# A change to a kernel

A Trainium2 kernel in raw Bass. Each change is traced through the code before it is run; then its result is given, and at the end why.

## The inputs

From the reference program:

~~~python
D_MODEL = 1024
BATCH = 1
SEQ = 512
DEPTH = 1
D_INNER = 2 * D_MODEL
D_ATTN = D_INNER // 2
D_SSM = D_INNER - D_ATTN
SB_HEAD_DIM = 64
SB_HEADS = D_ATTN // SB_HEAD_DIM
SSM_HEAD_DIM = 64
SSM_HEADS = D_SSM // SSM_HEAD_DIM
SSM_GROUPS = 2
SSM_STATE = 128
CONV_WIDTH = 4
SSD_CHUNK = 128
Q_BLOCK = 128
NORM_EPS = 1e-6
D_XBC = D_SSM + 2 * SSM_GROUPS * SSM_STATE
D_PROJ = 4 * D_ATTN + D_XBC + SSM_HEADS + D_SSM
DT_MIN = 1e-3
DT_MAX = 1e-1
DEPTH_2 = 2
ROPE_THETA = 500000.0
D_FF = 4 * D_MODEL
N_EVEN = (DEPTH_2 + 1) // 2
N_ODD = DEPTH_2 // 2
A_HEADS = 8
A_HEAD_DIM = 64
A_WIDTH = A_HEADS * A_HEAD_DIM
A_ROT_DIM = A_HEAD_DIM // 4
IDX_HEADS = 16
IDX_DIM = 64
TOPK_MAX = 256
B_GROUPS = 8
B_GROUP_DIM = 64
B_WIDTH = B_GROUPS * B_GROUP_DIM
CONV_WIDTH_2 = 3
EVEN_COLS = (A_WIDTH, A_WIDTH, A_WIDTH,
             IDX_HEADS * IDX_DIM, IDX_DIM, IDX_HEADS,
             B_WIDTH, B_WIDTH, B_WIDTH)
EVEN_IN_WIDTH = sum(EVEN_COLS)
EVEN_OUT_WIDTH = A_WIDTH + B_WIDTH
def setup_inputs(seed=0):
    out = dict(first_inputs(seed))
    for name, value in second_inputs(seed + 1).items():
        if name != "x":
            out[name + "_2"] = value
    return out
def setup_inputs(seed=0):
    import zlib
    import numpy as np
    out = dict(_drawn_inputs(seed))
    spreads = {}
    factors = {'conv_b': 4.149,
     'norm_mix_post_2': 3.173,
     'norm_ffn_pre_2': 3.345,
     'norm_ffn_post_2': 3.465,
     'odd_q_norm_2': 8.0,
     'odd_kv_norm_2': 4.819}
    for name, (base, spread) in spreads.items():
        noise = np.random.default_rng([zlib.crc32(name.encode()), seed]).standard_normal(out[name].shape)
        drawn = base * np.exp(spread * noise) if base else spread * noise
        out[name] = jnp.asarray(drawn.astype(out[name].dtype))
    for name, factor in factors.items():
        out[name] = (out[name] * factor).astype(out[name].dtype)
    return out
~~~

## The kernel

This version passes the check below. Parts that the changes do not touch are left out, as marked.

~~~python
import math
from contextlib import ExitStack
import concourse.bass as bass
from concourse import mybir
F32 = mybir.dt.float32
F32R = mybir.dt.float32r
I32 = mybir.dt.int32
ACT = mybir.ActivationFunctionType
ALU = mybir.AluOpType
AX = mybir.AxisListType.X
P = 128
SEQ = 512
DM = 1024
TT = SEQ // P
KT = DM // P
UNIT = 2048
NEG = -1e30
DROPPED = -3e38
CHOSEN = -2e38
EPS = 1e-6
H1 = 16
HD = 64
GROUPS = 2
HG = H1 // GROUPS
XBC_T = 12
A_H = 8
TOPK = 128
C_H = 16
C_QK = 96
C_NOPE = 64
Q_RANK = 384
KV_RANK = 256
D_FF = 4096
THETA = 500000.0
N_PARAMS = 16
ROUNDER = 1.5 * 2.0 ** 23
TWO_PI = [6.28125, 1014 / 2.0 ** 19, 2 * math.pi - 6.28125 - 1014 / 2.0 ** 19]
PI_BELOW = 3.1415925
CLAMP = 20.0
IDX_AT = {1: 0, 2: 256, 3: 640}
def phase_table():
    def rounds(n):
        return [n] * 4, [n, n, n, 0]
# ... lines 44 to 60 left out
def transpose_table():
    rows = [("params", 2, 0), ("h", 8, 1), ("y_attn", 8, 1), ("scan", 10, 0), ("y_ssm", 8, 1), ("mix0", 8, 1),
            ("qi", 8, 0), ("ki", 1, 0), ("qk", 8, 0), ("attn", 4, 1), ("ffn0", 8, 1), ("mix1", 8, 1),
            ("cq", 3, 1), ("ckv", 2, 1), ("heads", 2 * C_H, 0), ("lat", 8, 1), ("ffn1", 8, 1)]
    n, split, table = 0, 0, {}
    for name, groups, is_split in rows:
        table[name] = (n, split)
        n += groups
        split += groups * is_split
    return table
def build_program(nc, x, c, w_ada, b_ada, norm_in_gain, w_in, conv_w, conv_b, dt_bias, a_log, d_skip,
# ... lines 72 to 75 left out
    PH = phase_table()
    TR = transpose_table()
    ctx = ExitStack()
    sems = {}
    def S(name):
        if name not in sems:
            sems[name] = ctx.enter_context(nc.semaphore(name))
        return sems[name]
    cursor = [(nc.sbuf_base + 63) // 64 * 64]
    def at(name, shape, dtype=F32, offset=None):
        size = 4
        for n in shape[1:]:
            size *= n
        if offset is None:
            offset = cursor[0]
            cursor[0] += (size + 31) // 32 * 32
        return nc.alloc_sbuf_tensor_at(name, shape, dtype, offset=offset)
# ... lines 93 to 98 left out
    ident = at("ident", [P, P])
# ... lines 100 to 106 left out
    mask_q = at("mask_q", [P, P], F32R)
# ... lines 108 to 125 left out
    KB = 1024
    def arena(name, shape, kb, dtype=F32):
        return at(name, shape, dtype, offset=A0 + int(kb * KB))
# ... lines 129 to 171 left out
    v2 = arena("v2", [P, TT, 512], 34.5)
# ... lines 173 to 177 left out
    qkt = arena("qkt", [P, KT, SEQ], 78)
    rt = arena("rt", [P, 4, TT * H1 * 8], 94)
    bias_q = arena("bias_q", [P, TT, SEQ], 0, F32R)
    pr = [arena("pr0", [P, 1280], 8), arena("pr1", [P, 1280], 13)]
    prt = [arena("prt0", [P, 1280], 18), arena("prt1", [P, 1280], 23)]
    mx = arena("mx", [P, 2, TT], 77.625)
    den = arena("den", [P, 2, TT], 77.75)
# ... lines 185 to 195 left out
    q_tm = arena("q_tm", [P, TT, C_H * C_QK], 27)
    k_tm = arena("k_tm", [P, TT, C_H, C_QK], 51)
    v3 = arena("v3", [P, TT, DM], 75)
    rtm = arena("rtm", [P, 4, TT * C_H * 16], 0)
    qth = [arena(f"qth{s}", [P, SEQ], 2 * s) for s in range(2)]
    kth = [arena(f"kth{s}", [P, SEQ], 4 + 2 * s) for s in range(2)]
    pr3 = [arena("pr30", [P, 1280], 8), arena("pr31", [P, 1280], 16)]
    prt3 = [arena("prt30", [P, 1280], 21), arena("prt31", [P, 1280], 91)]
    mx3 = arena("mx3", [P, 2, TT], 14)
    den3 = arena("den3", [P, 2, TT], 14.5)
    mix3 = arena("mix3", [P, TT, DM], 27)
    assert A0 + 102 * KB <= nc.sbuf_usable_end, (A0, nc.sbuf_usable_end)
    PDT = ctx.enter_context(nc.psum_tensor("PDT", [P, 4, SEQ], F32))
    PM = ctx.enter_context(nc.psum_tensor("PM", [P, 4, SEQ], F32))
    PD = [PDT[:, b, :] for b in range(4)]
    PX = [PM, PDT]
    C_C, C_CW, C_CB, C_SBG, C_SSG, C_MIX, C_FFN = 0, 8, 56, 68, 76, 84, 100
    C_QN, C_KN, C_CW2 = 0, 3, 5
    ROWS_A, ROWS_B = 116, 17
    SB_CHUNKS = [[(1, 0), (3, 384)], [(2, 0)], [(0, 0)]]
    SB_FIRST = [0, 512, 768]
    SB_WIDE = [512, 256, 512]
    SB_AT = {1: (0, 0), 3: (0, 384), 2: (1, 0), 0: (2, 0)}
    QB_AT = {3: (0, 0), 2: (1, 0), 0: (1, 384), 1: (2, 0)}
    QB_FIRST = {3: 0, 2: 512, 0: 896, 1: 1024}
    def kmajor(w):
        return w.rearrange("(k p) n -> p k n", p=P)
# ... lines 223 to 228 left out
    def wview(t, kn, n):
        return t[:, 0:kn * n].rearrange("p (k n) -> p k n", k=kn)
    def fl(ap):
        return ap.bitcast(F32)
    def loop(eng, n, body):
        if n == 1:
            body(0)
        else:
            with eng.Fori(0, n) as i:
                body(i)
    def dyn(t, i, b):
        return t[:, bass.ds(i * 4 + b, 1), :]
    def phase_done(eng, name):
        names = list(PH)
        after = PH[names[names.index(name) + 1]][1]
        for b in range(4):
            if after[b] > PH[name][1][b]:
                eng.wait_ge(S(f"bank_free{b}"), after[b])
    def full_wait(eng, name, b, r, unit):
        if b < 3:
            eng.wait_ge(S(f"bank_full{b}"), r + (PH[name][2][b] + 1))
        else:
            eng.wait_ge(S("w_used"), unit + 1)
# ... lines 252 to 254 left out
        def load(dst, src, sem="params"):
            sp.dma_start(dst, src).then_inc(S(sem), 16)
        def unit(u, par, kn, n, src):
            if not isinstance(u, int) or u >= 2:
                sp.wait_ge(S("w_split"), u - 1)
            sp.dma_start(wview(wraw[par], kn, n), src).then_inc(S(f"w_loaded{par}"), 16)
        def columns(name, w, n_chunks, c0, k0=0):
            u0 = PH[name][0]
            def body(i):
                cc = c0 + i * 512 if isinstance(i, int) else sp.snap(i * 512 + c0)
                for h in range(2):
                    par = (u0 + h) % 2
                    unit(i * 2 + (u0 + h), par, 4, 512,
                         w[:, k0 + 4 * h:k0 + 4 * h + 4, bass.ds(cc, 512)])
            loop(sp, n_chunks, body)
        def mlp(name, j):
            u0 = PH[name][0]
            def up(i, d):
                cc = i * 1024 + 512 * d if isinstance(i, int) else sp.snap(i * 1024 + 512 * d)
                return [w1_v[j][:, 4 * h:4 * h + 4, bass.ds(cc, 512)] for h in range(2)]
            def down(i, d):
                kk = i * 8 + 4 * d if isinstance(i, int) else sp.snap(i * 8 + 4 * d)
                return [w2_v[j][:, bass.ds(kk, 4), 512 * h:512 * h + 512] for h in range(2)]
            def four(i, first, srcs):
                for n, s in enumerate(srcs):
                    unit(i * 8 + (u0 + first + n), (u0 + first + n) % 2, 4, 512, s)
# ... lines 281 to 363 left out
    def _(pe):
        mm = nc.tensor.matmul
        def bank_wait(name, b, r):
            pe.wait_ge(S(f"bank_free{b}"), r + PH[name][1][b])
        def unit_wait(u):
            pe.wait_ge(S("w_split"), u + 1)
        def tm(bank, n, act, k0, ws, kn, nn, c0, start, stop, t):
            hi, lo = act
            wh, wl = wview(whi[ws], kn, nn), wview(wlo[ws], kn, nn)
            for k in range(kn):
                sth, stl = hi[:, k0 + k, t * P:t * P + P], lo[:, k0 + k, t * P:t * P + P]
                mm(bank, sth, wh[:, k, c0:c0 + n], start=start and k == 0, stop=False)
                mm(bank, sth, wl[:, k, c0:c0 + n], start=False, stop=False)
                last = mm(bank, stl, wh[:, k, c0:c0 + n], start=False, stop=stop and k == kn - 1)
            return last
        def fm(bank, act, k0, ws, f, start, stop):
            hi, lo = act
            wh, wl = wview(whi[ws], 4, 512), wview(wlo[ws], 4, 512)
            for k in range(4):
                sth, stl = wh[:, k, f * P:f * P + P], wl[:, k, f * P:f * P + P]
                mm(bank, sth, hi[:, k0 + k, :], start=start and k == 0, stop=False)
                mm(bank, sth, lo[:, k0 + k, :], start=False, stop=False)
                last = mm(bank, stl, hi[:, k0 + k, :], start=False, stop=stop and k == 3)
            return last
        def full(last, b):
            last.then_inc(S("w_used" if b == 3 else f"bank_full{b}"), 1)
# ... lines 390 to 404 left out
        def chunks(name, n, feature_major):
            loop(pe, n, lambda i: two_units(name, 0, i, i, 2, feature_major))
        def transposes(name, nk, src):
            for k in range(nk):
                n = TR[name][0] + k
                pe.wait_ge(S("tr_read"), max(TR[name][0], n - 3))
                for t in range(TT):
                    last = nc.tensor.transpose(PM[:, k % 4, t * P:t * P + P], src(t, k), ident[:, :])
                last.then_inc(S("tr_done"), 1)
        def transposed(name, nk):
            pe.wait_ge(S("tr_read"), TR[name][0] + nk)
        def mlp(name, layer):
            u0 = PH[name][0]
            def up(first, r, i):
                two_units(name, first, r, i, 8, True)
            def down(par, first, r, i, m):
                pe.wait_ge(S("hidden_ready"), m * 4 + (32 * layer + 4))
                for h in range(2):
                    unit_wait(i * 8 + (u0 + first + h))
                    for b in range(4):
                        bank_wait(name, b, r + h)
                        full(tm(PD[b], 512, (mh_hi[par], mh_lo[par]), 0, (u0 + first + h) % 2, 4, 512,
                                0, True, True, b), b)
# ... lines 428 to 437 left out
        pe.wait_ge(S("params_c"), 16)
        nc.tensor.transpose(PM[:, 3, 0:8], prm_a[0:8, :], ident[0:8, 0:8]).then_inc(S("tr_done"), 1)
        pe.wait_ge(S("c_split"), 1)
        def ada(name, j, first, chi, clo):
# ... lines 442 to 455 left out
        nc.tensor.transpose(PM[:, 2, 0:ROWS_A], prm_a[0:ROWS_A, :], ident[0:ROWS_A, 0:ROWS_A])
        nc.tensor.transpose(PM[:, 2, P:P + ROWS_B], prm_b[0:ROWS_B, :], ident[0:ROWS_B, 0:ROWS_B]).then_inc(S("tr_done"), 1)
        for j in range(1, 4):
            ada("ada_ss", j, 2 * j, chi, clo)
# ... lines 460 to 465 left out
        def sb_scores(h):
            p0, ft = HD * (h % 2), h // 2
            for n, blocks in enumerate(SB_CHUNKS):
                if h:
                    pe.wait_ge(S("sb_weights"), 3 * (h - 1) + n + 1)
                for m, (s, c0) in enumerate(blocks):
                    w = SEQ - s * P
                    mm(PM[:, n, c0:c0 + w], kt[p0:p0 + HD, ft, s * P:s * P + P], qt[p0:p0 + HD, ft, s * P:SEQ],
                       start=m == 0, stop=False, skip_group_check=True)
                    last = mm(PM[:, n, c0:c0 + P], identr[:, :], mask_t[:, :], start=False, stop=False,
                              skip_group_check=True)
                last.then_inc(S("sb_z"), 1)
# ... lines 478 to 492 left out
        def sb_values(h):
            if h >= 2:
                pe.wait_ge(S("sb_out"), h - 1)
            pe.wait_ge(S("sb_weights"), 3 * h + 3)
            for t in range(TT):
                for s in range(t + 1):
                    cj, cc = SB_AT[s]
                    a = SB_FIRST[cj] + cc + (t - s) * P
                    last = mm(PM[:, 3, (h % 2) * 256 + t * HD:(h % 2) * 256 + t * HD + HD], sb_w[:, a:a + P],
                              vo[:, s, h * HD:h * HD + HD], start=s == 0, stop=s == t)
            last.then_inc(S("sb_pv"), 1)
# ... lines 504 to 532 left out
        mm(PM[:, 3, 64:128], tri_gt[:, :], dts[:, 1, :], start=True, stop=True)
        mm(PM[:, 3, 128:192], ones[:, :], dts[:, 1, :], start=True, stop=True).then_inc(S("scan_cum"), 1)
        for g in range(GROUPS):
            for t in range(TT):
# ... lines 537 to 541 left out
        for t in range(TT):
            pe.wait_ge(S("ldm_made"), t + 1)
            for g in range(GROUPS):
# ... lines 545 to 551 left out
                if t:
# ... lines 553 to 555 left out
                    mm(PM[:, 3, :], xbc[:, 10 + g, t * P:t * P + P], hst[:, g * 512:g * 512 + 512],
                       start=True, stop=True).then_inc(S("scan_off"), 1)
                pe.wait_ge(S("scan_m"), n + 1)
                if n:
# ... lines 560 to 564 left out
                if t < TT - 1:
# ... lines 566 to 570 left out
                    mm(PM[:, 3, :], b_tm[:, t, g * P:g * P + P], xdte[:, g * 512:g * 512 + 512],
                       start=True, stop=True).then_inc(S("scan_st"), 1)
        pe.wait_ge(S("y_ssm_made"), TT)
        transposes("y_ssm", 8, lambda t, k: yt[:, t, k * P:k * P + P])
# ... lines 575 to 589 left out
        for h in range(H1):
            p0 = HD * (h % 2)
            for t in range(1, TT):
                if h:
                    pe.wait_ge(S("idx_relu"), 3 * (h - 1) + t)
                mm(PM[:, t - 1, 0:(t + 1) * P], qit[p0:p0 + HD, h // 2, t * P:t * P + P],
                   kit[p0:p0 + HD, 0:(t + 1) * P], start=True, stop=True).then_inc(S("idx_dots"), 1)
        chunks("qk2", 2, False)
        two_units("v2", 0, 0, 0, 2, False)
        chunks("gates", 3, True)
        pe.wait_ge(S("qk_roped"), 1)
        transposes("qk", 8, lambda t, k: qk_tm[:, t, k * P:k * P + P])
        transposed("qk", 8)
        def logits(base, h, q, k, bias, need):
            s = h % 2
            X = PX[s]
            for t in (3, 2, 0, 1):
                b, c0 = QB_AT[t]
                w = (t + 1) * P
                mm(X[:, b, c0:c0 + w], q(t), k(w), start=t != 0, stop=False, skip_group_check=True)
                bw = bias(t)
                last = mm(X[:, b, c0 + w - bw.shape[1]:c0 + w], identr[:, :], bw, start=False, stop=t != 2,
                          skip_group_check=True)
                if t != 2:
                    last.then_inc(S("att_logits"), 1)
        def probs_out(base, h, p, pt, v):
            s = h % 2
            X = PX[s]
            n = base + h
            pe.wait_ge(S("att_exps"), 4 * n + 4)
            at_block = 0
            for t in (3, 2, 0, 1):
                for j in range(t + 1):
                    last = nc.tensor.transpose(X[:, at_block // 4, (at_block % 4) * P:(at_block % 4) * P + P],
                                               p[s][:, QB_FIRST[t] + j * P:QB_FIRST[t] + j * P + P], ident[:, :])
                    at_block += 1
            last.then_inc(S("att_turned"), 1)
        def values(base, h, pt, v):
            s = h % 2
            n = base + h
            pe.wait_ge(S("att_pt"), 2 * n + 2)
            if n >= 2:
                pe.wait_ge(S("att_out"), n - 1)
            for t in range(TT):
                for j in range(t + 1):
                    a = QB_FIRST[t] + j * P
                    last = mm(PX[s][:, 3, t * HD:t * HD + HD], pt[s][:, a:a + P], v(j, h), start=j == 0, stop=j == t)
            last.then_inc(S("att_pv"), 1)
        def sparse_logits(h):
            if h >= 2:
                pe.wait_ge(S("att_pt"), 2 * (h - 1))
            p0, f = HD * (h % 2), h // 2
            logits(0, h, lambda t: qkt[p0:p0 + HD, f, t * P:t * P + P], lambda w: qkt[p0:p0 + HD, 4 + f, 0:w],
                   lambda t: bias_q[:, t, 0:(t + 1) * P] if t else mask_q[:, :], None)
        pe.wait_ge(S("bias_made"), 3)
        phase_done(pe, "gates")
        for h in range(A_H + 1):
            if h < A_H:
                sparse_logits(h)
            if h:
                probs_out(0, h - 1, pr, prt, None)
                values(0, h - 1, prt, lambda j, hh: v2[:, j, hh * HD:hh * HD + HD])
        pe.wait_ge(S("att_out"), A_H)
        transposes("attn", 4, lambda t, k: v2[:, t, k * P:k * P + P])
        transposed("attn", 4)
# ... lines 655 to 686 left out
                        full(last, t)
        pe.wait_ge(S("mla_roped"), 1)
        phase_done(pe, "ukv")
        def latent_logits(h):
            s = h % 2
            if h >= 2:
                pe.wait_ge(S("att_pt"), 2 * (A_H + h - 1))
            for m, src in enumerate((lambda t: q_tm[:, t, h * C_QK:h * C_QK + C_QK], lambda t: k_tm[:, t, h, :])):
                for t in range(TT):
                    last = nc.tensor.transpose(PX[s][0:C_QK, m, t * P:t * P + P], src(t), ident[:, :])
                last.then_inc(S("tr_done"), 1)
            pe.wait_ge(S("tr_read"), TR["heads"][0] + 2 * h + 2)
            logits(A_H, h, lambda t: qth[s][0:C_QK, t * P:t * P + P], lambda w: kth[s][0:C_QK, 0:w],
                   lambda t: mask_q[:, :], None)
        for h in range(C_H + 1):
            if h < C_H:
                latent_logits(h)
            if h:
                probs_out(A_H, h - 1, pr3, prt3, None)
                values(A_H, h - 1, prt3, lambda j, hh: v3[:, j, hh * HD:hh * HD + HD])
        pe.wait_ge(S("att_out"), A_H + C_H)
        transposes("lat", 8, lambda t, k: v3[:, t, k * P:k * P + P])
        transposed("lat", 8)
# ... lines 710 to 715 left out
    def _(act):
        def hi(i, base, stride):
            if isinstance(i, int) and i * stride + base >= PH["end"][0]:
                return
            act.wait_ge(S(f"w_loaded{base % 2}"), i * (8 * stride) + 16 * (base // 2 + 1))
            if base >= 2:
                act.wait_ge(S("w_used"), i * stride + (base - 1))
            nc.scalar.activation(whi[base % 2][:, :], wraw[base % 2][:, :], ACT.Copy).then_inc(S("w_hi"), 1)
        def rounds(name, n, dst=None, func=ACT.Copy, scale=1.0, unrolled=False):
            u0 = PH[name][0]
            def body(i):
                hi(i, u0 + 1, 2)
                hi(i, u0 + 2, 2)
                for b in range(4):
                    if dst is not None:
                        full_wait(act, name, b, i, i * 2 + (u0 + 1))
                        nc.scalar.activation(dst(i, b), PD[b], func, scale=scale).then_inc(S(f"bank_free{b}"), 1)
            if unrolled:
                for i in range(n):
                    body(i)
            else:
                loop(act, n, body)
        def split_tiles(name, nk, gain, k0, after):
            act.wait_ge(S("w_used"), PH[after][0])
            for k in range(nk):
                act.wait_ge(S("tr_done"), TR[name][0] + k + 1)
                nc.scalar.activation(hhi[:, k0 + k, :], PM[:, k % 4, :], ACT.Copy, scale=gain(k))\
                    .then_inc(S("tr_hi"), 1)
        def copy_tiles(name, nk, dst):
            for k in range(nk):
                act.wait_ge(S("tr_done"), TR[name][0] + k + 1)
                nc.scalar.activation(dst(k), PM[:, k % 4, :], ACT.Copy).then_inc(S("tr_read"), 1)
        def squares(s, src, sem, need, d=DM):
            for t in range(TT):
                if sem is not None:
                    act.wait_ge(S(sem), need(t))
                if t or s:
                    act.wait_ge(S("squares"), TT * s + t - 1)
                nc.scalar.activation(junk[:, t % 2, 0:d], src(t), ACT.Square, accum_out=stat[:, s, t:t + 1])\
                    .then_inc(S("squares"), 1)
        def mlp(name, layer):
# ... lines 757 to 761 left out
                def relu(b):
                    full_wait(act, name, b, r, i * 8 + (u0 + first + 1))
                    if b >= 2:
                        act.wait_ge(S("hidden_ready"), base + (b - 1))
                    nc.scalar.activation(mh_r[:, b % 2, :], PD[b], ACT.Relu).then_inc(S(f"bank_free{b}"), 1)
                def part(b):
                    act.wait_ge(S("hidden_sq"), base + (b + 1))
                    nc.scalar.activation(mh_hi[MPAR[first]][:, b, :], mh_r[:, b % 2, :], ACT.Copy)\
                        .then_inc(S("hidden_hi"), 1)
# ... lines 771 to 780 left out
            def down(first, i):
                hi(i, u0 + first + 1, 8)
                hi(i, u0 + first + 2, 8)
            MPAR = {0: 0, 2: 1, 6: 0}
# ... lines 785 to 793 left out
        hi(0, 0, 0)
        act.wait_ge(S("tr_done"), 1)
        nc.scalar.activation(cact[:, :], PM[:, 3, 0:8], ACT.Silu).then_inc(S("tr_read"), 1)
        act.wait_ge(S("tr_read"), 1)
        nc.scalar.activation(chi[:, :, :], cact[:, :].unsqueeze(2).to_broadcast([P, KT, P]), ACT.Copy)\
            .then_inc(S("c_hi"), 1)
# ... lines 800 to 804 left out
        nc.scalar.activation(sinall[:, :, :], ang[:, :, :], ACT.Sin).then_inc(S("sines"), 1)
        nc.scalar.activation(ang_s[:, :, :], ang[:, :, :], ACT.Sin, scale=0.5).then_inc(S("sines"), 1)
        split_tiles("h", 8, lambda k: 1.0, 0, "ada_ss")
        rounds("q", 2, lambda i, b: dyn(qt, i, b), scale=HD ** -0.5)
        rounds("k", 2, lambda i, b: dyn(kt, i, b))
        rounds("v", 2, lambda i, b: vo[:, b, bass.ds(i * 512, 512)])
        def sb_head(h):
            for n in range(3):
# ... lines 813 to 815 left out
                act.wait_ge(S("sb_exp"), 3 * h + n + 1)
                nc.scalar.activation(sb_l[:, a], sb_l[:, a], ACT.Ln, bias=1.0).then_inc(S("sb_ln"), 1)
            if h:
                act.wait_ge(S("sb_tail"), 3 * h)
            for n in range(3):
                a = slice(SB_FIRST[n], SB_FIRST[n] + SB_WIDE[n])
                act.wait_ge(S("sb_softplus"), 3 * h + n + 1)
                nc.scalar.activation(sb_hi[:, a], sb_l[:, a], ACT.Copy).then_inc(S("sb_high"), 1)
            if h:
                act.wait_ge(S("sb_pv"), h)
# ... lines 826 to 842 left out
        act.wait_ge(S("dt_exp"), 2)
        nc.scalar.activation(dts[:, 0, :], dts[:, 0, :], ACT.Ln, bias=1.0).then_inc(S("dt_ln"), 1)
        for u in range(1, 5):
            hi(0, PH["ada_g"][0] + u, 0)
# ... lines 847 to 886 left out
        rounds("v2", 1, lambda i, b: v2[:, b, :])
        act.wait_ge(S("idx_sum"), 3 * H1)
        rounds("gates", 3, lambda i, b: [gb[:, b, :], gc[:, b, 2:SEQ + 2], xi[:, b, :]][i], unrolled=True)
        copy_tiles("qk", 8, lambda k: qkt[:, k, :])
        act.wait_ge(S("w_used"), PH["wo2"][0])
        for f in range(4):
            act.wait_ge(S("conv2_out"), f + 1)
            nc.scalar.activation(hhi[:, 4 + f, :], ca[:, f, :], ACT.Copy).then_inc(S("conv2_hi"), 1)
        def exps(base, h, p, m, d, scale):
            n, s = base + h, h % 2
            act.wait_ge(S("att_max"), n + 1)
            if h >= 2:
                act.wait_ge(S("att_turned"), n - 1)
                act.wait_ge(S("att_out"), n - 1)
            for t in (3, 2, 0, 1):
                b, c0 = QB_AT[t]
                w = (t + 1) * P
                nc.scalar.activation(p[s][:, QB_FIRST[t]:QB_FIRST[t] + w], PX[s][:, b, c0:c0 + w], ACT.Exp,
                                     bias=m[:, s, t:t + 1], scale=scale, accum_out=d[:, s, t:t + 1])\
                    .then_inc(S("att_exps"), 1)
        def turned(base, h, pt):
            n, s = base + h, h % 2
            act.wait_ge(S("att_turned"), n + 1)
            if h >= 2:
                act.wait_ge(S("att_pv"), n - 1)
            nc.scalar.activation(pt[s][:, 0:SEQ], PX[s][:, 0, :], ACT.Copy)\
                .then_inc(S("att_pt"), 1)
        for h in range(A_H + 1):
            if h < A_H:
                exps(0, h, pr, mx, den, HD ** -0.5)
            if h:
                turned(0, h - 1, prt)
        split_tiles("attn", 4, lambda k: 1.0, 0, "wo2")
        rounds("wo2", 2, lambda i, b: mix2[:, b, bass.ds(i * 512, 512)])
        phase_done(act, "wo2")
# ... lines 922 to 929 left out
        for name, dst, n in (("dq", cq, Q_RANK), ("dkv", kva, KV_RANK + 32)):
# ... lines 931 to 933 left out
            for b in range(4):
                full_wait(act, name, b, 0, u0 + 1)
                nc.scalar.activation(dst[:, b, :], PD[b][:, 0:n], ACT.Copy).then_inc(S(f"bank_free{b}"), 1)
        phase_done(act, "dkv")
        squares(9, lambda t: cq[:, t, :], None, None, Q_RANK)
# ... lines 939 to 948 left out
        u0 = PH["ukv"][0]
        hi(0, u0 + 1, 0)
        hi(0, u0 + 2, 0)
        def turn_q(h):
            s = h % 2
            act.wait_ge(S("tr_done"), TR["heads"][0] + 2 * h + 1)
            nc.scalar.activation(qth[s][0:C_QK, :], PX[s][0:C_QK, 0, :], ACT.Copy).then_inc(S("tr_read"), 1)
        for h in range(C_H + 1):
            if h < C_H:
                turn_q(h)
                exps(A_H, h, pr3, mx3, den3, C_QK ** -0.5)
            if h:
                turned(A_H, h - 1, prt3)
        split_tiles("lat", 8, lambda k: 1.0, 0, "wo3")
        rounds("wo3", 2, lambda i, b: mix3[:, b, bass.ds(i * 512, 512)])
        phase_done(act, "wo3")
# ... lines 965 to 971 left out
    def _(pool):
        g = nc.gpsimd
        def lo(i, base, stride):
            if base >= PH["end"][0]:
                return
            pool.wait_ge(S("w_hi"), i * stride + (base + 1))
            g.tensor_tensor(wlo[base % 2][:, :], wraw[base % 2][:, :], fl(whi[base % 2][:, :]), ALU.subtract)\
                .then_inc(S("w_split"), 1)
        def units(name, to):
            for u in range(PH[name][0] + 1, PH[to][0] + 1):
                lo(0, u, 0)
        def pairs(name, n):
            u0 = PH[name][0]
            def body(i):
                lo(i, u0 + 1, 2)
                lo(i, u0 + 2, 2)
            loop(pool, n, body)
        def rsqrt(s, n=1):
            for m in range(s, s + n):
                pool.wait_ge(S("mean_sq"), m + 1)
                g.tensor_tensor(rstd[:, m, :], stat[:, m, :], mhalf[:, :], ALU.pow).then_inc(S("rstd_done"), 1)
        g.memset(ident[:, :], 0.0).then_inc(S("filled"), 1)
        g.memset(ones[:, :], 1.0).then_inc(S("filled"), 1)
        g.memset(scratch[:, :], 0.0).then_inc(S("filled"), 1)
# ... lines 996 to 1050 left out
        def mlp(name, layer):
            u0 = PH[name][0]
            pool.wait_ge(S(f"post_mix{layer}"), TT)
            g.memset(mixm[:, :, :], 0.0).then_inc(S("acc_zero"), 1)
            for u in (1, 2):
                lo(0, u0 + u, 0)
            with pool.Fori(0, 3) as i:
                for u in range(3, 11):
                    lo(i, u0 + u, 8)
            for u in range(27, 33):
                lo(0, u0 + u, 0)
# ... lines 1062 to 1071 left out
    def _(dve):
        v = nc.vector
        chained = [0]
        def link(ins):
            chained[0] += 1
            ins.then_inc(S("dve_chain"), 1)
            dve.wait_ge(S("dve_chain"), chained[0])
        def split_tiles(name, nk, gain, k0):
            for k in range(nk):
                dve.wait_ge(S("tr_hi"), TR[name][1] + k + 1)
                v.scalar_tensor_tensor(out=hlo[:, k0 + k, :], in0=PM[:, k % 4, :], scalar=gain(k),
                                       in1=fl(hhi[:, k0 + k, :]), op0=ALU.mult, op1=ALU.subtract)\
                    .then_inc(S("tr_read"), 1)
        def mean_square(s, d=DM):
            dve.wait_ge(S("squares"), TT * (s + 1))
            v.tensor_scalar(stat[:, s, :], stat[:, s, :], 1.0 / d, EPS, ALU.mult, ALU.add).then_inc(S("mean_sq"), 1)
            dve.wait_ge(S("rstd_done"), s + 1)
        def rope(view, heads, half, c, s, tmp):
            n = TT * heads * half
            shape = [P, TT, heads, half]
            cb = c[:, :, :].unsqueeze(2).to_broadcast(shape)
            sb = s[:, :, :].unsqueeze(2).to_broadcast(shape)
            x1, x2 = view[:, :, :, 0:half], view[:, :, :, half:2 * half]
            t = [tmp[:, j, 0:n].rearrange("p (a h d) -> p a h d", a=TT, h=heads) for j in range(4)]
            v.tensor_tensor(t[0], x1, cb, ALU.mult)
            v.tensor_tensor(t[1], x2, sb, ALU.mult)
            v.tensor_tensor(t[2], x2, cb, ALU.mult)
            link(v.tensor_tensor(t[3], x1, sb, ALU.mult))
            v.tensor_tensor(x1, t[0], t[1], ALU.subtract)
            link(v.tensor_tensor(x2, t[2], t[3], ALU.add))
        dve.wait_ge(S("c_hi"), 1)
        v.tensor_tensor(clo[:, :, :], cact[:, :].unsqueeze(2).to_broadcast([P, KT, P]), fl(chi[:, :, :]),
                        ALU.subtract).then_inc(S("c_split"), 1)
        dve.wait_ge(S("tr_done"), 2)
        v.tensor_copy(col_a[:, 0:ROWS_A], PM[:, 2, 0:ROWS_A])
        v.tensor_copy(col_b[:, 0:ROWS_B], PM[:, 2, P:P + ROWS_B]).then_inc(S("tr_read"), 1)
        dve.wait_ge(S("params"), 16 * N_PARAMS)
        dve.wait_ge(S("freqs"), 16)
# ... lines 1110 to 1119 left out
        for j, c0 in enumerate((DM, DM + 512, 0, 512)):
            full_unit = PH["ada_ss"][0] + 2 * j + 2
            dve.wait_ge(S("w_used"), full_unit)
            v.tensor_tensor(mod[:, c0:c0 + 512], PD[j], b_row[:, c0:c0 + 512], ALU.add).then_inc(S(f"bank_free{j}"), 1)
            if j < 2:
                dve.wait_ge(S(f"bank_free{j}"), 1)
# ... lines 1126 to 1140 left out
        def sb_emit(h):
            dve.wait_ge(S("sb_pv"), h + 1)
            v.tensor_copy(vo[:, :, h * HD:h * HD + HD],
                          PM[:, 3, (h % 2) * 256:(h % 2) * 256 + 256].rearrange("p (t d) -> p t d", t=TT))\
                .then_inc(S("sb_out"), 1)
        for h in range(H1):
            for n in range(3):
                a = slice(SB_FIRST[n], SB_FIRST[n] + SB_WIDE[n])
                dve.wait_ge(S("sb_z"), 3 * h + n + 1)
                if h:
                    dve.wait_ge(S("sb_split"), 3 * (h - 1) + n + 1)
                v.tensor_scalar(sb_l[:, a], PM[:, n, 0:SB_WIDE[n]], CLAMP, None, ALU.min).then_inc(S("sb_clamped"), 1)
            if h:
                sb_emit(h - 1)
# ... lines 1155 to 1171 left out
        dve.wait_ge(S("bank_free0"), PH["z_ssm"][1][0])
        v.tensor_scalar(dts[:, 0, :], dts[:, 5, :], CLAMP, None, ALU.min).then_inc(S("dt_clamped"), 1)
        phase_done(dve, "xbc")
        dve.wait_ge(S("pads"), 1)
# ... lines 1176 to 1212 left out
        def per_head(row, t, g, n=HG):
            a = t * H1 + g * HG
            return dts[:, row, a:a + n].unsqueeze(2).to_broadcast([P, n, HD])
        def heads(ap):
            return ap.rearrange("p (h d) -> p h d", d=HD)
        for t in range(TT):
# ... lines 1219 to 1263 left out
        for t in range(TT):
            v.tensor_scalar(yt[:, t, :], yt[:, t, :], rstd[:, 2, t:t + 1], None, ALU.mult).then_inc(S("y_ssm_made"), 1)
        split_tiles("y_ssm", 8, lambda k: col_a[:, C_SSG + k:C_SSG + k + 1], 0)
        u0 = PH["wout_s"][0]
        def add_mix(i):
            for b in range(4):
                full_wait(dve, "wout_s", b, i, i * 2 + (u0 + 1))
                m = mix[:, b, bass.ds(i * 512, 512)]
                v.tensor_tensor(m, PD[b], m, ALU.add).then_inc(S(f"bank_free{b}"), 1)
# ... lines 1273 to 1283 left out
        def normed(s, sem):
            mean_square(s)
            for t in range(TT):
                v.tensor_scalar(xn[:, t, :], xres[:, t, :], rstd[:, s, t:t + 1], None, ALU.mult).then_inc(S(sem), 1)
        def post_norm(s, m, row, sem):
            mean_square(s)
            for t in range(TT):
                link(v.scalar_tensor_tensor(out=m[:, t, :], in0=m[:, t, :], scalar=rstd[:, s, t:t + 1], in1=row[:, :],
                                            op0=ALU.mult, op1=ALU.mult))
                v.tensor_tensor(xres[:, t, :], xres[:, t, :], m[:, t, :], ALU.add).then_inc(S(sem), 1)
# ... lines 1294 to 1305 left out
        for h in range(H1):
            for t in range(1, TT):
# ... lines 1308 to 1315 left out
                else:
                    v.tensor_scalar(sc, r, w, None, ALU.mult).then_inc(S("idx_sum"), 1)
        for r in range(TOPK // 8):
            for t in range(1, TT):
# ... lines 1320 to 1336 left out
        dve.wait_ge(S("pads"), 2)
        dve.wait_ge(S("tr_read"), TR["qk"][0] + 8)
        link(v.tensor_tensor(gc[:, :, 2:SEQ + 2], gc[:, :, 2:SEQ + 2], xi[:, :, :], ALU.mult))
        for f in range(4):
# ... lines 1341 to 1347 left out
            dve.wait_ge(S("conv2_hi"), f + 1)
            v.tensor_tensor(hlo[:, 4 + f, :], ca[:, f, :], fl(hhi[:, 4 + f, :]), ALU.subtract)\
                .then_inc(S("conv2_done"), 1)
        def row_max(base, h, m, scale):
            n, s = base + h, h % 2
            if h >= 2:
                dve.wait_ge(S("att_exps"), 4 * (n - 1))
            for q, t in enumerate((3, 2, 0, 1)):
                b, c0 = QB_AT[t]
                dve.wait_ge(S("att_logits"), 3 * n + [1, 2, 2, 3][q])
                op = v.reduce_max(m[:, s, t:t + 1], PX[s][:, b, c0:c0 + (t + 1) * P], AX, negate=True)
            link(op)
            v.tensor_scalar(m[:, s, :], m[:, s, :], scale, None, ALU.mult).then_inc(S("att_max"), 1)
        def emit(base, h, pt, d, dst):
            n, s = base + h, h % 2
            dve.wait_ge(S("att_turned"), n + 1)
            if h >= 2:
                dve.wait_ge(S("att_pv"), n - 1)
            v.tensor_copy(pt[s][:, SEQ:1280], PX[s][:, :, :].rearrange("p a b -> p (a b)")[:, SEQ:1280])\
                .then_inc(S("att_pt"), 1)
            dve.wait_ge(S("att_exps"), 4 * n + 4)
            link(v.reciprocal(d[:, s, :], d[:, s, :]))
            dve.wait_ge(S("att_pv"), n + 1)
            v.tensor_tensor(dst, PX[s][:, 3, 0:256].rearrange("p (t d) -> p t d", t=TT),
                            d[:, s, :].unsqueeze(2).to_broadcast([P, TT, HD]), ALU.mult).then_inc(S("att_out"), 1)
        for h in range(A_H + 1):
            if h < A_H:
                row_max(0, h, mx, HD ** -0.5)
            if h:
                emit(0, h - 1, prt, den, v2[:, :, (h - 1) * HD:h * HD])
        split_tiles("attn", 4, lambda k: 1.0, 0)
        dve.wait_ge(S("row_mix0"), 16)
        post_norm(5, mix2, row_b, "post_mix0")
        normed(6, "ffn0_made")
        split_tiles("ffn0", 8, lambda k: col_a[:, C_FFN + k:C_FFN + k + 1], 0)
        def mlp(name, layer):
            u0 = PH[name][0]
            MPAR = {0: 0, 2: 1, 6: 0}
            def up(first, i, m):
                base = m * 4 + 32 * layer
                def square(b, r):
                    dve.wait_ge(S(f"bank_free{b}"), r + (PH[name][1][b] + 1))
                    v.tensor_tensor(mh_r[:, b % 2, :], mh_r[:, b % 2, :], mh_r[:, b % 2, :], ALU.mult)\
                        .then_inc(S("hidden_sq"), 1)
                def low(b):
                    dve.wait_ge(S("hidden_hi"), base + (b + 1))
                    v.tensor_tensor(mh_lo[MPAR[first]][:, b, :], mh_r[:, b % 2, :], fl(mh_hi[MPAR[first]][:, b, :]),
                                    ALU.subtract).then_inc(S("hidden_ready"), 1)
# ... lines 1396 to 1404 left out
            def down(first, r, i):
                for h in range(2):
                    for b in range(4):
                        full_wait(dve, name, b, r + h, i * 8 + (u0 + first + h))
                        m = mixm[:, b, 512 * h:512 * h + 512]
                        v.tensor_tensor(m, PD[b], m, ALU.add).then_inc(S(f"bank_free{b}"), 1)
# ... lines 1411 to 1426 left out
        for t in range(TT):
            v.tensor_scalar(cq[:, t, :], cq[:, t, :], rstd[:, 9, t:t + 1], None, ALU.mult).then_inc(S("cq_made"), 1)
        mean_square(10, KV_RANK)
        for t in range(TT):
# ... lines 1431 to 1450 left out
        q4 = q_tm[:, :, :].rearrange("p t (h d) -> p t h d", d=C_QK)
        rope(q4[:, :, :, C_NOPE:C_QK], C_H, 16, cosm, sinm, rtm)
        v.tensor_copy(kva[:, 0, 0:8], kva[:, 0, 8:16]).then_inc(S("mla_roped"), 1)
        def turn_k(h):
            s = h % 2
            dve.wait_ge(S("tr_done"), TR["heads"][0] + 2 * h + 2)
            v.tensor_copy(kth[s][0:C_QK, :], PX[s][0:C_QK, 1, :]).then_inc(S("tr_read"), 1)
        for h in range(C_H + 1):
            if h < C_H:
                turn_k(h)
                row_max(A_H, h, mx3, C_QK ** -0.5)
            if h:
                emit(A_H, h - 1, prt3, den3, v3[:, :, (h - 1) * HD:h * HD])
        split_tiles("lat", 8, lambda k: 1.0, 0)
        dve.wait_ge(S("row_mix1"), 16)
        post_norm(11, mix3, row_b, "post_mix1")
# ... lines 1467 to 1472 left out
NAMES = ["x", "c", "w_ada", "b_ada", "norm_in_gain", "w_in", "conv_w", "conv_b", "dt_bias", "a_log", "d_skip",
# ... lines 1474 to 1477 left out
def kernel(**inputs):
# ... lines 1479 to 1483 left out
    for name in NAMES:
        a = np.ascontiguousarray(inputs[name])
        arrays[f"in_{name}"] = a
        args.append(nc.dram_tensor(f"in_{name}", a.shape, mybir.dt.from_np(a.dtype), kind="ExternalInput").ap())
    args.append(nc.dram_tensor("out_0", (1, SEQ, DM), F32, kind="ExternalOutput").ap())
# ... lines 1489 to 1492 left out
~~~

## The check

Each version is built for the chip and then run in the instruction-level simulator with its race detector on. The run must end, and the outputs must be finite and agree with the reference within bounds. A version can fail by a data race, a semaphore race, a deadlock, NaN or inf, wrong values, a read of memory that it has not written, or a refusal by the build. The simulator fills memory that was never written with NaN and refuses most reads of bytes that still belong to an earlier tile. The race detector takes semaphore waits and drains, with what follows from them, as order. Queue order serves between TensorE's matmuls and transposes, except in the row-tile case below; on another engine it does not order a compute instruction's write after an earlier compute instruction's read, whatever the distance. It also counts as data races, when nothing orders them, two engines on one PSUM bank and 32-partition quadrant, reads included; two matmuls from different row tiles of one tiling mode into one bank and quadrant; and two Pool instructions in which different Q7 cores both read or both write the same 16 partitions, the cores being counted from each operand's start partition. A wait on an engine's compute instruction covers its earlier compute instructions. Most reads of SBUF or PSUM bytes last written under another tensor's name are refused, padding included.

## Change 1, to the kernel above

~~~diff
--- before.py
+++ after.py
@@ -600,9 +600,8 @@
         pe.wait_ge(S("qk_roped"), 1)
         transposes("qk", 8, lambda t, k: qk_tm[:, t, k * P:k * P + P])
         transposed("qk", 8)
-        def logits(base, h, q, k, bias, need):
-            s = h % 2
-            X = PX[s]
+        def logits(n, q, k, bias):
+            X = PX[n % 2]
             for t in (3, 2, 0, 1):
                 b, c0 = QB_AT[t]
                 w = (t + 1) * P
@@ -612,43 +611,39 @@
                           skip_group_check=True)
                 if t != 2:
                     last.then_inc(S("att_logits"), 1)
-        def probs_out(base, h, p, pt, v):
-            s = h % 2
-            X = PX[s]
-            n = base + h
+        def turn_probs(n, p):
+            X = PX[n % 2]
             pe.wait_ge(S("att_exps"), 4 * n + 4)
             at_block = 0
             for t in (3, 2, 0, 1):
                 for j in range(t + 1):
                     last = nc.tensor.transpose(X[:, at_block // 4, (at_block % 4) * P:(at_block % 4) * P + P],
-                                               p[s][:, QB_FIRST[t] + j * P:QB_FIRST[t] + j * P + P], ident[:, :])
+                                               p[n % 2][:, QB_FIRST[t] + j * P:QB_FIRST[t] + j * P + P], ident[:, :])
                     at_block += 1
             last.then_inc(S("att_turned"), 1)
-        def values(base, h, pt, v):
-            s = h % 2
-            n = base + h
+        def values(n, pt, v):
+            c0 = 256 * (n % 2)
             pe.wait_ge(S("att_pt"), 2 * n + 2)
             if n >= 2:
                 pe.wait_ge(S("att_out"), n - 1)
             for t in range(TT):
                 for j in range(t + 1):
                     a = QB_FIRST[t] + j * P
-                    last = mm(PX[s][:, 3, t * HD:t * HD + HD], pt[s][:, a:a + P], v(j, h), start=j == 0, stop=j == t)
+                    last = mm(PM[:, 3, c0 + t * HD:c0 + t * HD + HD], pt[n % 2][:, a:a + P], v(j),
+                              start=j == 0, stop=j == t)
             last.then_inc(S("att_pv"), 1)
-        def sparse_logits(h):
-            if h >= 2:
-                pe.wait_ge(S("att_pt"), 2 * (h - 1))
-            p0, f = HD * (h % 2), h // 2
-            logits(0, h, lambda t: qkt[p0:p0 + HD, f, t * P:t * P + P], lambda w: qkt[p0:p0 + HD, 4 + f, 0:w],
-                   lambda t: bias_q[:, t, 0:(t + 1) * P] if t else mask_q[:, :], None)
         pe.wait_ge(S("bias_made"), 3)
         phase_done(pe, "gates")
         for h in range(A_H + 1):
             if h < A_H:
-                sparse_logits(h)
+                if h >= 2:
+                    pe.wait_ge(S("att_pt"), 2 * (h - 1))
+                p0, f = HD * (h % 2), h // 2
+                logits(h, lambda t: qkt[p0:p0 + HD, f, t * P:t * P + P], lambda w: qkt[p0:p0 + HD, 4 + f, 0:w],
+                       lambda t: bias_q[:, t, 0:(t + 1) * P] if t else mask_q[:, :])
             if h:
-                probs_out(0, h - 1, pr, prt, None)
-                values(0, h - 1, prt, lambda j, hh: v2[:, j, hh * HD:hh * HD + HD])
+                turn_probs(h - 1, pr)
+                values(h - 1, prt, lambda j: v2[:, j, (h - 1) * HD:h * HD])
         pe.wait_ge(S("att_out"), A_H)
         transposes("attn", 4, lambda t, k: v2[:, t, k * P:k * P + P])
         transposed("attn", 4)
@@ -687,23 +682,29 @@
                         full(last, t)
         pe.wait_ge(S("mla_roped"), 1)
         phase_done(pe, "ukv")
-        def latent_logits(h):
-            s = h % 2
-            if h >= 2:
-                pe.wait_ge(S("att_pt"), 2 * (A_H + h - 1))
-            for m, src in enumerate((lambda t: q_tm[:, t, h * C_QK:h * C_QK + C_QK], lambda t: k_tm[:, t, h, :])):
-                for t in range(TT):
-                    last = nc.tensor.transpose(PX[s][0:C_QK, m, t * P:t * P + P], src(t), ident[:, :])
-                last.then_inc(S("tr_done"), 1)
-            pe.wait_ge(S("tr_read"), TR["heads"][0] + 2 * h + 2)
-            logits(A_H, h, lambda t: qth[s][0:C_QK, t * P:t * P + P], lambda w: kth[s][0:C_QK, 0:w],
-                   lambda t: mask_q[:, :], None)
+        def turn_qk(h, m):
+            pe.wait_ge(S("tr_read"), TR["heads"][0] + 2 * h + m)
+            for t in range(TT):
+                src = k_tm[:, t, h, :] if m else q_tm[:, t, h * C_QK:h * C_QK + C_QK]
+                last = nc.tensor.transpose(PDT[0:C_QK, 3, t * P:t * P + P], src, ident[:, :])
+            last.then_inc(S("tr_done"), 1)
+        turn_qk(0, 0)
+        turn_qk(0, 1)
         for h in range(C_H + 1):
+            n = A_H + h
             if h < C_H:
-                latent_logits(h)
+                pe.wait_ge(S("att_pt"), 2 * (n - 1))
+                pe.wait_ge(S("tr_read"), TR["heads"][0] + 2 * h + 2)
+                qh, kh = qth[h % 2], kth[h % 2]
+                logits(n, lambda t: qh[0:C_QK, t * P:t * P + P], lambda w: kh[0:C_QK, 0:w], lambda t: mask_q[:, :])
+            if h + 1 < C_H:
+                turn_qk(h + 1, 0)
             if h:
-                probs_out(A_H, h - 1, pr3, prt3, None)
-                values(A_H, h - 1, prt3, lambda j, hh: v3[:, j, hh * HD:hh * HD + HD])
+                turn_probs(n - 1, pr3)
+            if h + 1 < C_H:
+                turn_qk(h + 1, 1)
+            if h:
+                values(n - 1, prt3, lambda j: v3[:, j, (h - 1) * HD:h * HD])
         pe.wait_ge(S("att_out"), A_H + C_H)
         transposes("lat", 8, lambda t, k: v3[:, t, k * P:k * P + P])
         transposed("lat", 8)
@@ -741,10 +742,10 @@
                 act.wait_ge(S("tr_done"), TR[name][0] + k + 1)
                 nc.scalar.activation(hhi[:, k0 + k, :], PM[:, k % 4, :], ACT.Copy, scale=gain(k))\
                     .then_inc(S("tr_hi"), 1)
-        def copy_tiles(name, nk, dst):
+        def copy_tiles(name, nk, dst, scale=lambda k: 1.0):
             for k in range(nk):
                 act.wait_ge(S("tr_done"), TR[name][0] + k + 1)
-                nc.scalar.activation(dst(k), PM[:, k % 4, :], ACT.Copy).then_inc(S("tr_read"), 1)
+                nc.scalar.activation(dst(k), PM[:, k % 4, :], ACT.Copy, scale=scale(k)).then_inc(S("tr_read"), 1)
         def squares(s, src, sem, need, d=DM):
             for t in range(TT):
                 if sem is not None:
@@ -887,35 +888,31 @@
         rounds("v2", 1, lambda i, b: v2[:, b, :])
         act.wait_ge(S("idx_sum"), 3 * H1)
         rounds("gates", 3, lambda i, b: [gb[:, b, :], gc[:, b, 2:SEQ + 2], xi[:, b, :]][i], unrolled=True)
-        copy_tiles("qk", 8, lambda k: qkt[:, k, :])
+        copy_tiles("qk", 8, lambda k: qkt[:, k, :], lambda k: HD ** -0.5 if k < 4 else 1.0)
         act.wait_ge(S("w_used"), PH["wo2"][0])
         for f in range(4):
             act.wait_ge(S("conv2_out"), f + 1)
             nc.scalar.activation(hhi[:, 4 + f, :], ca[:, f, :], ACT.Copy).then_inc(S("conv2_hi"), 1)
-        def exps(base, h, p, m, d, scale):
-            n, s = base + h, h % 2
-            act.wait_ge(S("att_max"), n + 1)
-            if h >= 2:
-                act.wait_ge(S("att_turned"), n - 1)
+        def exps(n, p, m, d):
+            s = n % 2
+            if n >= 2:
                 act.wait_ge(S("att_out"), n - 1)
-            for t in (3, 2, 0, 1):
+            for q, t in enumerate((3, 2, 0, 1)):
                 b, c0 = QB_AT[t]
                 w = (t + 1) * P
+                act.wait_ge(S("att_max"), 4 * n + q + 1)
                 nc.scalar.activation(p[s][:, QB_FIRST[t]:QB_FIRST[t] + w], PX[s][:, b, c0:c0 + w], ACT.Exp,
-                                     bias=m[:, s, t:t + 1], scale=scale, accum_out=d[:, s, t:t + 1])\
-                    .then_inc(S("att_exps"), 1)
-        def turned(base, h, pt):
-            n, s = base + h, h % 2
+                                     bias=m[:, s, t:t + 1], accum_out=d[:, s, t:t + 1]).then_inc(S("att_exps"), 1)
+        def turned(n, pt):
             act.wait_ge(S("att_turned"), n + 1)
-            if h >= 2:
+            if n >= 2:
                 act.wait_ge(S("att_pv"), n - 1)
-            nc.scalar.activation(pt[s][:, 0:SEQ], PX[s][:, 0, :], ACT.Copy)\
-                .then_inc(S("att_pt"), 1)
+            nc.scalar.activation(pt[n % 2][:, 0:SEQ], PX[n % 2][:, 0, :], ACT.Copy).then_inc(S("att_pt"), 1)
         for h in range(A_H + 1):
+            if h:
+                turned(h - 1, prt)
             if h < A_H:
-                exps(0, h, pr, mx, den, HD ** -0.5)
-            if h:
-                turned(0, h - 1, prt)
+                exps(h, pr, mx, den)
         split_tiles("attn", 4, lambda k: 1.0, 0, "wo2")
         rounds("wo2", 2, lambda i, b: mix2[:, b, bass.ds(i * 512, 512)])
         phase_done(act, "wo2")
@@ -949,16 +946,18 @@
         u0 = PH["ukv"][0]
         hi(0, u0 + 1, 0)
         hi(0, u0 + 2, 0)
-        def turn_q(h):
-            s = h % 2
+        def turned_q(h):
             act.wait_ge(S("tr_done"), TR["heads"][0] + 2 * h + 1)
-            nc.scalar.activation(qth[s][0:C_QK, :], PX[s][0:C_QK, 0, :], ACT.Copy).then_inc(S("tr_read"), 1)
+            nc.scalar.activation(qth[h % 2][0:C_QK, :], PDT[0:C_QK, 3, :], ACT.Copy, scale=C_QK ** -0.5)\
+                .then_inc(S("tr_read"), 1)
+        turned_q(0)
         for h in range(C_H + 1):
+            if h + 1 < C_H:
+                turned_q(h + 1)
+            if h:
+                turned(A_H + h - 1, prt3)
             if h < C_H:
-                turn_q(h)
-                exps(A_H, h, pr3, mx3, den3, C_QK ** -0.5)
-            if h:
-                turned(A_H, h - 1, prt3)
+                exps(A_H + h, pr3, mx3, den3)
         split_tiles("lat", 8, lambda k: 1.0, 0, "wo3")
         rounds("wo3", 2, lambda i, b: mix3[:, b, bass.ds(i * 512, 512)])
         phase_done(act, "wo3")
@@ -1348,33 +1347,31 @@
             dve.wait_ge(S("conv2_hi"), f + 1)
             v.tensor_tensor(hlo[:, 4 + f, :], ca[:, f, :], fl(hhi[:, 4 + f, :]), ALU.subtract)\
                 .then_inc(S("conv2_done"), 1)
-        def row_max(base, h, m, scale):
-            n, s = base + h, h % 2
-            if h >= 2:
-                dve.wait_ge(S("att_exps"), 4 * (n - 1))
+        def row_max(n, m):
             for q, t in enumerate((3, 2, 0, 1)):
                 b, c0 = QB_AT[t]
                 dve.wait_ge(S("att_logits"), 3 * n + [1, 2, 2, 3][q])
-                op = v.reduce_max(m[:, s, t:t + 1], PX[s][:, b, c0:c0 + (t + 1) * P], AX, negate=True)
-            link(op)
-            v.tensor_scalar(m[:, s, :], m[:, s, :], scale, None, ALU.mult).then_inc(S("att_max"), 1)
-        def emit(base, h, pt, d, dst):
-            n, s = base + h, h % 2
+                v.reduce_max(m[:, n % 2, t:t + 1], PX[n % 2][:, b, c0:c0 + (t + 1) * P], AX, negate=True)\
+                    .then_inc(S("att_max"), 1)
+        def turned(n, pt):
             dve.wait_ge(S("att_turned"), n + 1)
-            if h >= 2:
+            if n >= 2:
                 dve.wait_ge(S("att_pv"), n - 1)
-            v.tensor_copy(pt[s][:, SEQ:1280], PX[s][:, :, :].rearrange("p a b -> p (a b)")[:, SEQ:1280])\
+            v.tensor_copy(pt[n % 2][:, SEQ:1280], PX[n % 2][:, 1:3, :].rearrange("p a b -> p (a b)")[:, 0:1280 - SEQ])\
                 .then_inc(S("att_pt"), 1)
+        def emit(n, d, dst):
+            s = n % 2
             dve.wait_ge(S("att_exps"), 4 * n + 4)
             link(v.reciprocal(d[:, s, :], d[:, s, :]))
             dve.wait_ge(S("att_pv"), n + 1)
-            v.tensor_tensor(dst, PX[s][:, 3, 0:256].rearrange("p (t d) -> p t d", t=TT),
+            v.tensor_tensor(dst, PM[:, 3, 256 * s:256 * s + 256].rearrange("p (t d) -> p t d", t=TT),
                             d[:, s, :].unsqueeze(2).to_broadcast([P, TT, HD]), ALU.mult).then_inc(S("att_out"), 1)
         for h in range(A_H + 1):
             if h < A_H:
-                row_max(0, h, mx, HD ** -0.5)
+                row_max(h, mx)
             if h:
-                emit(0, h - 1, prt, den, v2[:, :, (h - 1) * HD:h * HD])
+                turned(h - 1, prt)
+                emit(h - 1, den, v2[:, :, (h - 1) * HD:h * HD])
         split_tiles("attn", 4, lambda k: 1.0, 0)
         dve.wait_ge(S("row_mix0"), 16)
         post_norm(5, mix2, row_b, "post_mix0")
@@ -1451,16 +1448,19 @@
         q4 = q_tm[:, :, :].rearrange("p t (h d) -> p t h d", d=C_QK)
         rope(q4[:, :, :, C_NOPE:C_QK], C_H, 16, cosm, sinm, rtm)
         v.tensor_copy(kva[:, 0, 0:8], kva[:, 0, 8:16]).then_inc(S("mla_roped"), 1)
-        def turn_k(h):
-            s = h % 2
+        def turned_k(h):
             dve.wait_ge(S("tr_done"), TR["heads"][0] + 2 * h + 2)
-            v.tensor_copy(kth[s][0:C_QK, :], PX[s][0:C_QK, 1, :]).then_inc(S("tr_read"), 1)
+            v.tensor_copy(kth[h % 2][0:C_QK, :], PDT[0:C_QK, 3, :]).then_inc(S("tr_read"), 1)
+        turned_k(0)
         for h in range(C_H + 1):
             if h < C_H:
-                turn_k(h)
-                row_max(A_H, h, mx3, C_QK ** -0.5)
+                row_max(A_H + h, mx3)
             if h:
-                emit(A_H, h - 1, prt3, den3, v3[:, :, (h - 1) * HD:h * HD])
+                turned(A_H + h - 1, prt3)
+            if h + 1 < C_H:
+                turned_k(h + 1)
+            if h:
+                emit(A_H + h - 1, den3, v3[:, :, (h - 1) * HD:h * HD])
         split_tiles("lat", 8, lambda k: 1.0, 0)
         dve.wait_ge(S("row_mix1"), 16)
         post_norm(11, mix3, row_b, "post_mix1")
~~~

### Trace

1. The hunks in order.
   - PE `logits`, `turn_probs`, `values`: heads are numbered globally by n. Value products move from `PX[s][:, 3, ...]` to PM bank 3, columns 256*(n%2). The sparse loop is inlined.
   - PE latent loop: `turn_qk` transposes q, then k, through PDT bank 3 one head ahead, on `tr_read`/`tr_done`.
   - ACT `copy_tiles`: gains a `scale` argument. The "qk" tiles 0..3 get HD ** -0.5.
   - ACT `exps`: waits on `att_max` per block (4 per head), with no scale. `turned` now precedes `exps`.
   - ACT latent: `turned_q` reads PDT bank 3, with the scale folded in.
   - DVE `row_max`: four `att_max` increments per head; the link, the multiply and the `att_exps` wait are gone.
   - DVE `turned`/`emit`: split. `emit` reads PM bank 3, and the copy reads banks 1 and 2.
   - DVE latent: `turned_k` reads PDT bank 3, between `turned` and `emit`.

2. Numbering. A_H = 8 and C_H = 16, so n runs 0..7 and 8..23. Since 8 is even, n % 2 equals h % 2 and PX[n % 2] selects the same buffer as before. The sparse loop passes h as n; the latent loop has n = A_H + h and passes n - 1 for the previous head. The lambdas for `v` use h inside the same trip, so the late binding is harmless.

3. `logits(n)` against the previous user of its buffer. It writes banks 0 to 2 by QB_AT. Head 2 waits `att_pt` >= 2, meaning ACT `turned(0)` and DVE `turned(0)`. Could a later head supply one of those two increments? `turned(1)` needs `att_turned` 2, which PE issues after `logits(2)` in its own queue, so it cannot. In the latent part, n = 8 waits 14, which is both copies of heads 0..6, and n = 23 waits 44, both copies of heads 0..21.

4. PM bank 3 shared by both parities: can PE write `values(n)` while DVE reads bank 3 in `emit(n-1)`? `values(n)` waits `att_pt` 2n+2, which needs DVE `turned(n)`. On DVE, trip n holds `turned(n-1)`, `emit(n-1)`, and trip n+1 holds `turned(n)`. The wait on `turned(n)` covers the earlier `emit(n-1)`. For n = 1: `att_pt` 4, after `emit(0)`. The suspicion closes there. The start flags clear bits over the bank, but the other half's data stays and is not accumulated further. The 256 columns at offset 0 or 256 fit the 512-column bank.

5. Does anything else touch PM bank 3 while the heads run? `logits` uses banks 0..2; `turn_probs` writes 10 blocks, the last at index 9, bank 2. The DVE copy reads `PX[n % 2][:, 1:3, :]`, columns 0..767, which is flat 512..1279, and ACT reads bank 0. Bank 3 is clear of them. The "attn" transposes wait `att_out` 8.

6. `row_max(n)` lost its `att_exps` wait: is `m[:, n % 2]` still safe to overwrite? ACT read it in `exps(n-2)`. DVE waited `att_exps` 4(n-2)+4 in `emit(n-2)`, in trip n-1, before `row_max(n)`. For n = 2 that is `att_exps` 4, from `emit(0)` in trip 1. Closed. `exps(n)` overwriting `p` follows `turned(n-1)`, which waited `att_turned` n; `den` is covered by `att_out` n-1.

7. Now the finer wait in `exps`. DVE runs, for head 0:
   - q=0, t=3: bank 0, `att_logits` 1, `att_max` becomes 1.
   - q=1, t=2: bank 1, columns 0..383, `att_logits` 2, `att_max` becomes 2.
   - q=2, t=0: QB_AT[0] = (1, 384), so bank 1, columns 384..511, `att_logits` 2, `att_max` becomes 3.
   - q=3, t=1: bank 2, `att_logits` 3, `att_max` becomes 4.

   ACT runs `act.wait_ge(S("att_max"), 4 * n + q + 1)`:
   - q=0 waits 1 and reads bank 0. DVE goes on to banks 1 and 2. No bank is shared.
   - q=1 waits 2 and reads bank 1, columns 0..383, with ACT.Exp.

   At that point DVE's next instruction is the `reduce_max` of t=0, also on bank 1. Its only wait is `att_logits` 2, which q=1 already needed.

8. Does any wait order the ACT Exp of t=2 with the DVE maximum of t=0? The Exp needs `att_max` 2, given by the maximum of t=2, not by that of t=0. The DVE instruction waits on no ACT semaphore: the printed `row_max` waits only on `att_logits`. The queue order of ACT and the queue order of DVE each stay within one engine. Thus the two reads are unordered in both directions. They touch different columns, but the same 2 KiB bank and all four quadrants. The Trainium skill's PSUM page says that ScalarE-read with VectorE-read on one bank × quadrant raises `PSUM_COLLISION`, disjoint columns included, and the check counts reads too. In the earlier form `att_max` rose once per head, after all four maxima, so Exp could not overlap them.

9. Is the overlap real rather than only formal? When `att_max` reaches 2 with `att_logits` already 2, DVE starts t=0 at once, while ACT is released or is finishing its Exp of bank 0. In either case no order exists between the pair, for all 24 heads, n = 0 included. The detector's order comes from waits and drains, and neither stands here.

10. The scale move. q is multiplied by HD ** -0.5 in "qk" tiles 0..3 (qkt f = 0..3, read as q) and by C_QK ** -0.5 in `turned_q`. The mask entries lose the factor; NEG = -1e30 is ample either way. The maximum negated is the bias of an unscaled Exp, so the softmax is unchanged.

11. The latent pipeline for deadlock. `turn_qk(0,0)` waits base+0, `turn_qk(0,1)` base+1 from `turned_q(0)`; `logits(8)` waits base+2 from `turned_k(0)`. PE then issues `turn_qk(1,0)`; ACT trip 0 does `turned_q(1)`, then `exps(8)`; PE `turn_qk(1,1)` waits base+3; DVE `turned_k(1)` follows `row_max(8)`. In trip 1 PE's `turn_probs(8)` needs `exps(8)`, then DVE `turned(8)` precedes `turned_k(2)`, and `emit(8)` comes after. In the last trip, h = 16, no turn remains. No cycle. PDT bank 3 alternates by `tr_done`/`tr_read`, and its value products have moved away, so the single bank has one user at a time. `turned_q(h+2)` overwriting `qth[h % 2]` follows transposes issued after `logits` of head h+1, so head h's reads are finished.

12. Weighing. Steps 2 to 6, 10 and 11 close. Steps 7 to 9 leave an unordered pair of reads on bank 1 of `PX[n % 2]` from sparse head 0 on, at the first attention head. The forecast is a data race by PSUM bank conflict, between the ACT Exp for t=2 and the DVE `reduce_max` for t=0, before any latent code is reached.

Verdict before the run: it fails with a data race (chance of passing: 4 in 100).

### Result

The version failed with a data race.

~~~text
PsumBankConflict: PSUM bank conflict (core 0): Activation READ(PM) and the earlier DVE READ(PM) both use PSUM bank 5, partitions 0-31, and nothing orders them: the earlier instruction is DVE instruction #576 and engine Activation is only synchronized with DVE instructions through #575.
Prior Instruction I-11894 : DVE TensorReduce wait:S[att_logits]>=2 out=[dt.float32@mx_139_set:[[8, 128], [1, 1]]] in=[dt.float32@PM_set+896:[[2048, 128], [1, 128]]] op=AluOpType.max axis=AxisListType.X negate=True  update:S[att_max]++1
Current Instruction I-9063 : ACT Activation wait:S[att_max]>=2 out=[dt.float32@pr0_135_set+512:[[1280, 128], [1, 384]], dt.float32@den_140_set+2:[[8, 128], [1, 1]]] in=[dt.float32@PM_set+512:[[2048, 128], [1, 384]], dt.float32@mx_139_set+2:[[8, 128], [1, 1]], 1, 0] func=ActivationFunctionType.Exp  update:S[att_exps]++1
~~~

## Trying a fix

Steps 7 and 8 found it: DVE instruction #576 is the t=0 maximum on PM bank 1, PSUM bank 5 in the message; the ACT Exp of t=2 waits only `att_max` 2, which is #575. Its wait must count 3; the other three blocks have sufficient counts.

~~~diff
--- before.py
+++ after.py
@@ -901,5 +901,5 @@
                 b, c0 = QB_AT[t]
                 w = (t + 1) * P
-                act.wait_ge(S("att_max"), 4 * n + q + 1)
+                act.wait_ge(S("att_max"), 4 * n + [1, 3, 3, 4][q])
                 nc.scalar.activation(p[s][:, QB_FIRST[t]:QB_FIRST[t] + w], PX[s][:, b, c0:c0 + w], ACT.Exp,
                                      bias=m[:, s, t:t + 1], accum_out=d[:, s, t:t + 1]).then_inc(S("att_exps"), 1)
~~~

At count 3 both maxima of bank 1 are done before the first Exp reads it, and DVE can only be on bank 2 or on the other buffer. Banks 0 and 2 hold one block each. The maxima wait on no Exp of the same head, so no deadlock arises, and four increments per head still meet the largest count. The remaining risk is a fault in the latent loop, which the failing run had not reached; its waits trace clean in the printed lines. Chance of passing: 88 in 100.

The patched version passed the check.

The run confirms the cause and shows no second fault that the check finds; the patched version was not run on a chip. The patch cures the fault and gives up only the overlap of the t=2 Exp with the t=0 maximum. Count 3 is the smallest that serves; 4 would also do. "DVE can only be on bank 2 or on the other buffer" is false: `emit` may read `PM[:, 3, ...]`, which is harmless here because no Exp reads bank 3. Bank 1's two increments in `row_max` could be merged into one on the t=0 maximum instead, with the counts in `exps` changed to three per head.

## Why change 1 failed

The deciding rule is that two engines on one PSUM bank and quadrant need an order, reads included. It comes from the check and from the PSUM page of the Trainium skill. Before the change these lines were protected because `att_max` rose once per head, after all four maxima.

A chip would be harmed whenever the reads overlap: the page measures ScalarE-read with VectorE-read, disjoint columns too, as raising `PSUM_COLLISION` with mostly wrong data. This kernel on a chip: not run.

The trace in hindsight. The forecast before the first run was right, and steps 7 and 8 decided it. Step 10 rested partly on left-out lines for the mask contents. The patched version differs from the failing one only in the Exp wait and passes, which settles the doubts closed in steps 3 to 6, 10 and 11 for the simulator.

To carry over. When one semaphore count per head becomes one per block, map each block to its PSUM bank: a consumer on another engine must be ordered against all of the producer's accesses to that bank in the same 32-partition quadrants, not just those to its own columns, even when both only read.
